# A change to a kernel

A Trainium2 kernel in raw Bass. Each change is traced through the code before it is run; then its result is given, and at the end why.

## The inputs

From the reference program:

~~~python
D_MODEL = 1024
BATCH = 1
SEQ = 1024
DEPTH = 2
GRID_W = 64
CTX_LEN = 256
N_MIXERS = 3
HEAD_DIM = 64
ROT_FREQS = HEAD_DIM // 4
ROPE_THETA = 10000.0
Q_BLOCK = 128
DIFF_HEADS = D_MODEL // (2 * HEAD_DIM)
DIFF_V_DIM = 2 * HEAD_DIM
SWA_Q_HEADS = D_MODEL // HEAD_DIM
SWA_KV_HEADS = 4
SWA_GROUP = SWA_Q_HEADS // SWA_KV_HEADS
WINDOW = 128
FOURIER_GROUPS = 4
FOURIER_GROUP_DIM = D_MODEL // FOURIER_GROUPS
N_GROUPS = 4
EXPERTS_PER_GROUP = 8
N_EXPERTS = N_GROUPS * EXPERTS_PER_GROUP
TOP_K = 2
D_EXPERT = 512
MOE_BLOCK = 128
EPS = 1e-6
NEG_INF = -1e30
kernel_name = 'hybrid_diffusion_trunk_diffattn_swa_fnet_hmoe'
_drawn_inputs = setup_inputs
def setup_inputs(seed: int = 0) -> dict:
    key = jax.random.key(seed)
    ks = iter(jax.random.split(key, 40))
    def nrm(shape, scale):
        return scale * jax.random.normal(next(ks), shape, jnp.float32)
    d = D_MODEL
    n_a = len(range(0, DEPTH, N_MIXERS))
    n_b = len(range(1, DEPTH, N_MIXERS))
    n_f = len(range(2, DEPTH, N_MIXERS))
    return {
        'x': nrm((BATCH, SEQ, d), 1.0),
        'c': nrm((BATCH, d), 1.0),
        'ctx': nrm((BATCH, CTX_LEN, d), 1.0),
        'c_ctx': nrm((d,), 1.0),
        'ada_w': nrm((DEPTH, d, 6 * d), 0.5 * d ** -0.5),
        'ada_b': nrm((DEPTH, 6 * d), 0.02),
        'norm1_g': 1.0 + nrm((DEPTH, d), 0.05),
        'norm2_g': 1.0 + nrm((DEPTH, d), 0.05),
        'a_wqkv': nrm((n_a, d, 3 * DIFF_HEADS * 2 * HEAD_DIM), d ** -0.5),
        'a_wo': nrm((n_a, DIFF_HEADS * DIFF_V_DIM, d), (DIFF_HEADS * DIFF_V_DIM) ** -0.5),
        'a_q_norm': 1.0 + nrm((n_a, HEAD_DIM), 0.05),
        'a_k_norm': 1.0 + nrm((n_a, HEAD_DIM), 0.05),
        'a_lambda_q1': nrm((n_a, HEAD_DIM), 0.1),
        'a_lambda_k1': nrm((n_a, HEAD_DIM), 0.1),
        'a_lambda_q2': nrm((n_a, HEAD_DIM), 0.1),
        'a_lambda_k2': nrm((n_a, HEAD_DIM), 0.1),
        'a_subln_g': 1.0 + nrm((n_a, DIFF_V_DIM), 0.05),
        'b_wqkv': nrm((n_b, d, (SWA_Q_HEADS + 2 * SWA_KV_HEADS) * HEAD_DIM), d ** -0.5),
        'b_wo': nrm((n_b, SWA_Q_HEADS * HEAD_DIM, d), (SWA_Q_HEADS * HEAD_DIM) ** -0.5),
        'b_q_norm': 1.0 + nrm((n_b, HEAD_DIM), 0.05),
        'b_k_norm': 1.0 + nrm((n_b, HEAD_DIM), 0.05),
        'b_sink': nrm((n_b, SWA_Q_HEADS), 0.5),
        'f_wo': nrm((n_f, d, d), d ** -0.5),
        'r_w1': nrm((DEPTH, d, N_GROUPS), d ** -0.5),
        'r_b1': nrm((DEPTH, N_GROUPS), 0.01),
        'r_w2': nrm((DEPTH, N_GROUPS, d, EXPERTS_PER_GROUP), d ** -0.5),
        'r_b2': nrm((DEPTH, N_GROUPS, EXPERTS_PER_GROUP), 0.01),
        'e_w13': nrm((DEPTH, N_EXPERTS, d, 2 * D_EXPERT), d ** -0.5),
        'e_w2': nrm((DEPTH, N_EXPERTS, D_EXPERT, d), D_EXPERT ** -0.5),
    }
def setup_inputs(seed=0):
    import zlib
    import numpy as np
    out = dict(_drawn_inputs(seed))
    spreads = {}
    factors = {'norm1_g': 4.963,
     'a_q_norm': 8.0,
     'a_k_norm': 8.0,
     'a_lambda_q1': 4.972,
     'a_lambda_q2': 8.0,
     'a_lambda_k2': 4.891,
     'a_subln_g': 3.336,
     'b_q_norm': 8.0,
     'b_k_norm': 8.0,
     'b_sink': 8.0,
     'r_b1': 8.0,
     'r_b2': 8.0}
    for name, (base, spread) in spreads.items():
        noise = np.random.default_rng([zlib.crc32(name.encode()), seed]).standard_normal(out[name].shape)
        drawn = base * np.exp(spread * noise) if base else spread * noise
        out[name] = __import__('jax').numpy.asarray(drawn.astype(out[name].dtype))
    for name, factor in factors.items():
        out[name] = (out[name] * factor).astype(out[name].dtype)
    return out
~~~

## The kernel

This version passes the check below. Parts that the changes do not touch are left out, as marked.

~~~python
import math
import concourse.bass as bass
from concourse import mybir
F32 = mybir.dt.float32
BF16 = mybir.dt.bfloat16
F32R = mybir.dt.float32r
I32 = mybir.dt.int32
ALU = mybir.AluOpType
ACT = mybir.ActivationFunctionType
AX = mybir.AxisListType.X
P = 128
D = 1024
KD = D // P
SEQ, CTX = 1024, 256
TX, TC = SEQ // P, CTX // P
TA = TX + TC
NTOK = SEQ + CTX
HALF = 512
# ... lines 19 to 22 left out
NG, EPG = 4, 8
NE = NG * EPG
# ... lines 25 to 30 left out
TILES = [TA, TX]
C_ID, C_TRI, C_IOTA, C_PREV, C_NEXT = 0, 128, 256, 384, 512
# ... lines 33 to 35 left out
def build(nc, x, c, ctx, c_ctx, ada_w, ada_b, norm1_g, norm2_g, a_wqkv, a_wo, a_q_norm, a_k_norm,
          a_lambda_q1, a_lambda_k1, a_lambda_q2, a_lambda_k2, a_subln_g, b_wqkv, b_wo, b_q_norm,
          b_k_norm, b_sink, r_w1, r_b1, r_w2, r_b2, e_w13, e_w2, consts, out):
    ds = bass.ds
# ... lines 40 to 42 left out
    mod_d = dram("mod_d", [2, 2, 6 * D])
    qk_d = dram("qk_d", [16, 2, P, NTOK])
    v_d = dram("v_d", [NTOK, 256])
    o_d = dram("o_d", [TA, P, D])
    xs_d = dram("xs_d", [NTOK, D])
    h2_d = dram("h2_d", [NTOK, D])
# ... lines 49 to 52 left out
    ident = cst[:, C_ID:C_ID + P]
# ... lines 54 to 59 left out
    neghalf = sb("neghalf", [P, TA * 2])
# ... lines 61 to 68 left out
    wrt = sb("wrt", [P, 2, KD, NG + NE])
    brt = sb("brt", [P, 2, NG + NE])
    colw = sb("colw", [P, 40])
    mod_a = sb("mod_a", [P, 2, KD])
    mod_b = sb("mod_b", [P, 2, KD])
    logits = sb("logits", [P, TA, NG + NE])
    wsel = sb("wsel", [P, 2, TA])
    rowtab = sb("rowtab", [P, NBT], I32)
    toktab = sb("toktab", [P, NBT], I32)
# ... lines 78 to 87 stand in the diff
            self.at += (size + 63) // 64 * 64
            assert self.at <= limit, (self.tag, name, self.at, limit)
            return t
    psum = nc.alloc_psum_tensor("psum", [P, 8, HALF], F32)
    def sem(name):
        return nc.alloc_semaphore(name)
    s_phase = sem("s_phase")
    phases = {}
    def phase_end(eng):
        phases[eng] = phases.get(eng, 0) + 1
        eng.drain().then_inc(s_phase, 1)
        eng.wait_ge(s_phase, 5 * phases[eng])
    class Chain:
        def __init__(self, name):
            self.sem, self.base, self.n = sem(name), 0, 0
        def link(self, eng, ins):
            self.n += 1
            ins.then_inc(self.sem, 1)
            eng.wait_ge(self.sem, self.base + self.n)
        def trips(self, eng, n, body):
            if n == 1:
                return body(0)
            start, self.n = self.base + self.n, 0
            per = None
            with eng.Fori(0, n) as i:
                per = self.per_trip
                self.base, self.n = start + i * per, 0
                body(i)
                assert self.n == per, (self.n, per)
            self.base, self.n = start + n * per, 0
    dvec, actc, poolc = Chain("s_dve_chain"), Chain("s_act_chain"), Chain("s_pool_chain")
    def trips(eng, n, body, chain=None, links=0):
        if chain is None:
            if n == 1:
                return body(0)
            with eng.Fori(0, n) as i:
                body(i)
            return
        chain.per_trip = links
        chain.trips(eng, n, body)
    s_settled = sem("s_settled")
    def settled(eng, s, value):
        eng.wait_ge(s, value)
        if not isinstance(value, int):
            eng.sem_inc(s_settled, 1)
# ... lines 133 to 137 left out
    A = Arena("ada")
# ... lines 139 to 145 left out
    def sp_setup(sp):
# ... lines 147 to 151 left out
        for l in range(2):
            wv = ada_w[l].rearrange("(k p) n -> p k n", p=P)
            def body(i):
                for par in range(2):
                    n = 2 * i + par
                    sp.wait_ge(s_adafree, l * NCH + n + 1)
                    sp.dma_start(adaw[:, par], wv[:, :, ds(n * HALF, HALF)]).then_inc(s_adaw[par], 16)
                    sp.dma_start(adab[:, par], ada_b[l:l + 1, ds(n * HALF, HALF)].broadcast_to([2, HALF])).then_inc(s_adaw[par], 16)
            trips(sp, NCH // 2, body)
    def act_small_loads(act):
# ... lines 162 to 165 left out
        for dst, src in vecs:
            act.dma_start(dst, src.broadcast_to([P, HD])).then_inc(s_small, 16)
            n += 16
        act.dma_start(sinks[:, :], b_sink.broadcast_to([P, 16])).then_inc(s_small, 16)
        act.dma_start(subg[:, :], a_subln_g.rearrange("o e -> e o")).then_inc(s_small, 16)
        n += 32
        for l in range(2):
            act.dma_start(wrt[:, l, :, 0:NG], r_w1[l].rearrange("(k p) g -> p k g", p=P)).then_inc(s_small, 16)
            act.dma_start(brt[:, l, 0:NG], r_b1[l:l + 1, :].broadcast_to([P, NG])).then_inc(s_small, 16)
            act.dma_start(brt[:, l, NG:], r_b2[l:l + 1].rearrange("o g e -> o (g e)").broadcast_to([P, NE])).then_inc(s_small, 16)
            n += 48
            for g in range(NG):
                act.dma_start(wrt[:, l, :, NG + g * EPG:NG + (g + 1) * EPG],
                              r_w2[l, g].rearrange("(k p) e -> p k e", p=P)).then_inc(s_small, 16)
                n += 16
        return n
    n_small = 16 * (8 + 2 + 2 * (3 + NG))
    def act_setup(act):
        assert act_small_loads(act) == n_small
        act.wait_ge(s_ct, 1)
        nc.scalar.activation(cs[:, :, :], psum[:, 0, 0:16].rearrange("p (s k) -> p s k", s=2), ACT.Silu).then_inc(s_cs, 1)
        act.sem_inc(s_adaput[0], 16)
        act.sem_inc(s_adaput[1], 16)
        for l in range(2):
            def body(i):
                for par in range(2):
                    n = 2 * i + par
                    act.wait_ge(s_adafree, l * NCH + n + 3)
                    act.dma_start(mod_d[l, :, ds(n * HALF, HALF)], adar[:, par]).then_inc(s_adaput[par], 16)
            trips(act, NCH // 2, body)
        for par in range(2):
# ... lines 197 to 200 left out
    def pe_setup(pe):
        pe.wait_ge(s_const, 16)
        pe.wait_ge(s_crow, 32)
        nc.tensor.transpose(psum[:, 0, 0:16], crow[:, :], ident[0:16, 0:16]).then_inc(s_ct, 1)
        pe.wait_ge(s_cs, 1)
        for l in range(2):
            def body(i):
                for par in range(2):
                    n = 2 * i + par
                    pe.wait_ge(s_adaw[par], 16 + 32 * (l * NCH // 2 + i + 1))
                    pe.wait_ge(s_adafree, l * NCH + n + 1)
                    for k in range(KD):
                        ins = nc.tensor.matmul(psum[0:2, 1 + par, :], cs[:, :, k], adaw[:, par, k], start=(k == 0), stop=(k == KD - 1))
                    ins.then_inc(s_adaacc, 1)
# ... lines 215 to 221 left out
            def body(i):
                for par in range(2):
                    n = 2 * i + par
                    dve.wait_ge(s_adaacc, l * NCH + n + 1)
                    dve.wait_ge(s_adaw[par], 16 + 32 * (l * NCH // 2 + i + 1))
                    dve.wait_ge(s_adaput[par], 16 + 16 * (l * NCH // 2 + i))
                    nc.vector.tensor_tensor(adar[:, par], psum[0:2, 1 + par, :], adab[:, par], ALU.add).then_inc(s_adafree, 1)
# ... lines 229 to 244 left out
    s_pxfree, s_pss, s_prs = sem("s_pxfree"), sem("s_pss"), sem("s_prs")
# ... lines 246 to 254 left out
    A = Arena("prep", after_hT)
# ... lines 256 to 259 left out
    pss = A("ss", [P, 2])
    prs = A("rs", [P, 2])
# ... lines 262 to 288 left out
        for T0, src, nt, s, r0 in sources(l):
# ... lines 290 to 292 left out
            def body(i):
                for par in range(2):
                    t = 2 * i + par
                    sp.wait_ge(s_pxfree, T0 + t + 1)
                    sp.dma_start(pxt[:, par], src[ds(t * P, P), :]).then_inc(s_px[par], 16)
                    if l:
                        sp.dma_start(py2[:, par], y_d[ds(2 * r0 + t * 2 * P, 2 * P), :].rearrange("(p c) n -> p c n", c=2)).then_inc(s_px[par], 16)
# ... lines 300 to 302 left out
    def act_prep(act, l):
        for T0, src, nt, s, r0 in sources(l):
            def body(i):
                for par in range(2):
# ... lines 307 to 310 left out
                    else:
                        act.wait_ge(s_pu, T - TA + 1)
                        act.dma_start(xs_d[ds(r0 + t * P, P), :], pxt[:, par]).then_inc(s_pst[par], 16)
                    act.wait_ge(s_pxn, T + 1)
                    nc.scalar.activation(psq[:, par], pxt[:, par], ACT.Square, scale=1 / 32, accum_out=pss[:, par:par + 1]).then_inc(s_pss, 1)
                for par in range(2):
                    t = 2 * i + par
                    act.wait_ge(s_ptp, T0 + t + 1)
                    for k in range(4):
                        ins = nc.scalar.activation(hT[:, k, ds(t * P + s * SEQ, P)], psum[:, 2 * par, k * P:(k + 1) * P], ACT.Identity,
                                                   bias=mod_b[:, s, k:k + 1], scale=mod_a[:, s, k:k + 1])
                    ins.then_inc(s_pta, 1)
            act.wait_ge(s_colt, 2 + 2 * l)
            trips(act, nt // 2, body)
# ... lines 325 to 331 stand in the diff
    def pool_prep(pool, l):
        for T0, src, nt, s, r0 in sources(l):
# ... lines 334 to 340 stand in the diff
        dvec.link(dve, nc.vector.tensor_scalar(ut, yt[:, 0], wt[:, 0:1], None, ALU.mult))
        dvec.link(dve, nc.vector.scalar_tensor_tensor(ut, yt[:, 1], wt[:, 1:2], ut, ALU.mult, ALU.add))
        dvec.link(dve, nc.vector.tensor_tensor(ut, ut, g2, ALU.mult))
        return nc.vector.tensor_tensor(xt, xt, ut, ALU.add)
    def dve_prep(dve, l):
        if l == 0:
            dve.sem_inc(s_pxfree, 2)
            dve.sem_inc(s_ptd, 2)
        dve_cols(dve, l)
        for T0, src, nt, s, r0 in sources(l):
# ... lines 351 to 383 left out
        for T0, src, nt, s, r0 in sources(l):
            def body(i):
                for par in range(2):
                    T = T0 + 2 * i + par
                    pe.wait_ge(s_pxn, T + 3)
                    pe.wait_ge(s_pta, T + 1)
                    pe.wait_ge(s_ptd, T + 1)
                    for k in range(KD):
                        ins = nc.tensor.transpose(psum[:, 2 * par + k // 4, (k % 4) * P:(k % 4 + 1) * P], pxn[:, par, k * P:(k + 1) * P], ident)
                    ins.then_inc(s_ptp, 1)
# ... lines 394 to 396 left out
    s_qsq, s_qms, s_qrs, s_qxn, s_qt2 = sem("s_qsq"), sem("s_qms"), sem("s_qrs"), sem("s_qxn"), sem("s_qt2")
# ... lines 398 to 402 left out
    A = Arena("qkv", Q.at)
# ... lines 404 to 406 left out
    qms = A("ms", [P, 2, 8])
    qrs = A("rs", [P, 2, 8])
# ... lines 409 to 436 left out
    def pe_qkv(pe, l):
        if l == 0:
            pe.sem_inc(s_qwfree, 2)
        for ntrip, nch, nt, kind, heads, U0, R0, C0 in SECTIONS[l]:
            def body(i):
                def transposes(j):
                    R = R0 + nch * nt * i + j
# ... lines 444 to 466 left out
    def act_qkv(act, l):
# ... lines 468 to 471 left out
        for ntrip, nch, nt, kind, heads, U0, R0, C0 in SECTIONS[l]:
            def body(i):
                def evac(j):
                    R = R0 + nch * nt * i + j
# ... lines 476 to 483 left out
                for j in range(nch * nt):
                    U = U0 + nch * nt * i + j
                    act.wait_ge(s_qacc, U + 1)
                    if kind == "v":
                        nc.scalar.activation(V[:, j % nt, (j // nt) * HALF:(j // nt + 1) * HALF], psum[:, j % 2, :], ACT.Copy).then_inc(s_qaccfree, 1)
                    if kind == "kv":
                        nc.scalar.activation(vstg[:, j, :], psum[:, j % 2, 256:512], ACT.Copy).then_inc(s_vev, 1)
                    if heads:
                        nc.scalar.activation(qsq[:, j % 2, 0:heads * HD], psum[:, j % 2, 0:heads * HD], ACT.Square, scale=1 / 8).then_inc(s_qsq, 1)
# ... lines 493 to 497 left out
        for par in range(2):
            act.wait_ge(s_qst[par], 16 + 32 * [40, 66][l] // 2)
    def pool_qkv(pool, l):
        settled(pool, s_rope, l + 1)
        for ntrip, nch, nt, kind, heads, U0, R0, C0 in SECTIONS[l]:
            if not heads:
                continue
            def body(i):
                which = i if l == 0 else int(kind == "kv")
# ... lines 507 to 513 stand in the diff
                    for b in range(2):
                        for a in range(2):
                            o = a * 32 + b * 16
                            if isinstance(which, int):
                                sn = rope[:, which, 1, t, o:o + 16].unsqueeze(1).broadcast_to([P, heads, 16])
# ... lines 519 to 523 left out
    def dve_qkv(dve, l):
        dvec.link(dve, nc.vector.tensor_scalar(gains[:, 2 * l], gains[:, 2 * l], SCALE, None, ALU.mult))
        for w in range(2):
# ... lines 527 to 531 left out
            dst = rope[:, w, 1].rearrange("p t (a b f) -> p t a b f", a=2, b=2)
# ... lines 533 to 538 left out
        for ntrip, nch, nt, kind, heads, U0, R0, C0 in SECTIONS[l]:
            if not heads:
                continue
            def body(i):
                which = i if l == 0 else int(kind == "kv")
                n = heads * HD
                def low(j):
                    R, m = R0 + nch * nt * i + j, heads // 2 * P
# ... lines 547 to 549 left out
                for j in range(nch * nt):
                    R = R0 + nch * nt * i + j
# ... lines 552 to 558 left out
                    nc.vector.tensor_tensor(xn3, psum[:, par, 0:n].rearrange("p (h d) -> p h d", d=HD),
                                            qrs[:, par, 0:heads].unsqueeze(2).broadcast_to([P, heads, HD]), ALU.mult).then_inc(s_qxn, 1)
                    dve.wait_ge(s_qxn, R + 1)
                    dve.sem_inc(s_qaccfree, 1)
# ... lines 563 to 568 left out
                    dve.wait_ge(s_qt2, R + 1)
                    dve.wait_ge(s_qtr, R - 1 + 2)
                    nc.vector.tensor_tensor(qrot[:, par, 0:n], qt1[:, par, 0:n], qt2[:, par, 0:n], ALU.add).then_inc(s_qrot, 1)
                low(nch * nt - 1)
            if l == 0:
                dve.sem_inc(s_qtr, 2)
                dve.sem_inc(s_qev, 2)
            trips(dve, ntrip, body, dvec, nch * nt)
    s_kt = sem("s_kt")
    s_aq = [sem("s_aq0"), sem("s_aq1")]
    s_score, s_nmax, s_exp = sem("s_score"), sem("s_nmax"), sem("s_exp")
    s_mix, s_b6, s_b7, s_b6free, s_b7free = sem("s_mix"), sem("s_b6"), sem("s_b7"), sem("s_b6free"), sem("s_b7free")
    s_sumsq, s_fac, s_facdone, s_sinkexp = sem("s_sumsq"), sem("s_fac"), sem("s_facdone"), sem("s_sinkexp")
# ... lines 582 to 588 stand in the diff
    vw = B("vw", [P, 2, 3, 256])
    es = B("es", [P, 2, 2])
    A = Arena("att", max(A.at, B.at))
    aq = A("q", [P, 2, 2, 4, 2, P], F32R)
    prob = A("prob", [P, 2 * NTOK])
# ... lines 594 to 598 left out
    rden = A("rden", [P, 2, 2])
# ... lines 600 to 602 left out
    ssq = A("ssq", [P, 2, 1])
    fac = A("fac", [P, 2, 1])
    on = A("on", [P, 2, P])
    oTs = A("oTs", [P, 2, KD, P])
    KWID = CTX + 3 * P
    def probs(l, j, m, lo, hi):
        at = m * NTOK if l == 0 else (2 * (j % 2) + m) * KWID
        return prob[:, at + lo:at + hi]
# ... lines 611 to 635 left out
    for l, ntrip, t0, kinds, nblk in [(0, TX // 2, 0, ("all", "all"), (10, 10)), (0, 1, TX, ("ctx", "ctx"), (2, 2)),
                                      (1, 1, 0, ("first", "last"), (4, 4)), (1, TX // 2 - 1, 1, ("mid", "mid"), (5, 5))]:
        plan = Plan(l, kinds, nblk, (u6, u7, units))
# ... lines 639 to 642 left out
    def at(plan, i):
# ... lines 644 to 646 left out
    def win_no(plan, i):
        return pair_no(plan, i) - (PARTS[0][1] + PARTS[1][1])
    def sp_att(sp, l):
# ... lines 650 to 658 left out
        for pl, ntrip, t0, kinds, nblk, plan in PARTS:
            if pl != l:
                continue
            def body(i):
                for par in range(2):
                    t = tile_of(t0, kinds, i, par)
                    if l:
                        sp.wait_ge(s_winfree, 2 * win_no(plan, i) + par + 1)
# ... lines 667 to 669 left out
                        sp.dma_start(vw[:, par, 0:w, :], v_d[ds(lo * P, w * P), :].rearrange("(b p) n -> p b n", p=P)).then_inc(s_win[par], 16)
                    for half in range(2):
                        sp.wait_ge(s_score, 8 * (4 * pair_no(plan, i) + 2 * par + half) + 8)
                        src = qk_d[4 * half:4 * half + 4, :, :, ds(t * P, P)]
                        for rows in range(2):
                            for m in range(2):
# ... lines 676 to 699 stand in the diff
            pe.sem_inc(s_score, 16)
        pe.wait_ge(s_kt, 64 if l == 0 else 144)
        for pl, ntrip, t0, kinds, nblk, plan in PARTS:
            if pl != l:
                continue
            def body(i):
                b6, b7, u0 = at(plan, i)
                def scores(j, m):
# ... lines 708 to 710 left out
                    if l and h == 0 and m == 0:
                        pe.wait_ge(s_win[par], 80 * (win_no(plan, i) + 1))
                    pe.wait_ge(s_exp, 2 * (u0 + j) + m + 1)
# ... lines 714 to 743 left out
                def turn(j, bank, lo, hi, extra=None):
                    for b in range(lo, hi):
                        ins = nc.tensor.transpose(psum[:, bank, (b - lo) * P:(b - lo + 1) * P], block(j, b), ident)
                    if extra is not None:
                        ins = nc.tensor.transpose(psum[:, bank, 3 * P:4 * P], on[:, extra % 2], ident)
                    ins.then_inc(s_b6 if bank == 6 else s_b7, 1)
# ... lines 750 to 785 left out
    def act_att(act, l):
        for pl, ntrip, t0, kinds, nblk, plan in PARTS:
            if pl != l:
                continue
            def body(i):
                b6, b7, u0 = at(plan, i)
                def expo(j, m):
                    width = nblk[j // 8] * P
# ... lines 794 to 845 left out
        for par in range(2):
            act.wait_ge(s_ost[par], 16 + 16 * sum(p[1] for p in PARTS if p[0] <= l))
    def dve_att(dve, l):
        for pl, ntrip, t0, kinds, nblk, plan in PARTS:
            if pl != l:
                continue
            def body(i):
                b6, b7, u0 = at(plan, i)
                def peak(j, m):
                    width = nblk[j // 8] * P
                    score = psum[:, 3 * m:3 * m + 3, :].rearrange("p b n -> p (b n)")[:, 0:width]
                    dve.wait_ge(s_score, 2 * (u0 + j) + m + 1 + 16)
                    if l == 0:
                        nc.vector.reduce_max(nmax[:, j % 2, m:m + 1], score, AX, negate=True).then_inc(s_nmax, 1)
                    else:
                        h = 2 * (j % 8) + m
                        dvec.link(dve, nc.vector.reduce_max(mx[:, j % 2, m:m + 1], score, AX, negate=True))
                        nc.vector.tensor_tensor(nmax[:, j % 2, m:m + 1], mx[:, j % 2, m:m + 1], negsink[:, h:h + 1], ALU.min).then_inc(s_nmax, 1)
                def weigh(j):
                    width = nblk[j // 8] * P
                    q = j % 2
# ... lines 867 to 873 stand in the diff
                    dvec.link(dve, nc.vector.scalar_tensor_tensor(coef[:, q], den[:, q, 0:1], neglam[:, 0:1], rden[:, q, 1:2], ALU.mult, ALU.mult))
                    nc.vector.scalar_tensor_tensor(mix[:, q, 0:width], probs(l, j, 1, 0, width), coef[:, q], probs(l, j, 0, 0, width), ALU.mult, ALU.add).then_inc(s_mix, 1)
                def factor(j):
                    q = j % 2
                    dvec.link(dve, nc.vector.scalar_tensor_tensor(epsum[:, q], den[:, q, 0:1], EPS, den[:, q, 0:1], ALU.mult, ALU.mult))
                    dve.wait_ge(s_sumsq, u0 + j + 1)
                    nc.vector.scalar_tensor_tensor(ssq[:, q], ssq[:, q], 1 / P, epsum[:, q], ALU.mult, ALU.add).then_inc(s_fac, 1)
                def finish(j):
                    q = j % 2
                    dve.wait_ge(s_b7, b7 + plan.use7[j, "o"] + 1)
                    if l == 0:
                        dve.wait_ge(s_facdone, u0 + j + 1)
                        nc.vector.tensor_scalar(on[:, q], psum[:, 7, 0:P], fac[:, q], None, ALU.mult).then_inc(s_b7free, 1)
# ... lines 887 to 895 left out
                for j in range(16):
# ... lines 897 to 903 left out
                        peak(j + 1, 1)
                    if l == 0:
                        factor(j)
                    if j < 15:
                        weigh(j + 1)
# ... lines 909 to 915 stand in the diff
    s_h2t, s_h2ta, s_h2td, s_rl, s_rld = [sem(n) for n in ("s_h2t", "s_h2ta", "s_h2td", "s_rl", "s_rld")]
    s_x1st = [sem("s_x1st0"), sem("s_x1st1")]
    s_h2st = [sem("s_h2st0"), sem("s_h2st1")]
# ... lines 919 to 925 stand in the diff
    xsq = A("sq", [P, 2, D])
    xss = A("ss", [P, 2])
    xrs = A("rs", [P, 2])
# ... lines 929 to 1061 stand in the diff
    ru = A("ru", [P, TA, 16])
    re = A("re", [P, TA, 8, NE])
    pre = A("pre", [P, TA, NE])
    tot = A("tot", [P, NE])
    er = A("er", [P, 8, NE])
    eri = A("eri", [P, 2, NE], I32)
# ... lines 1068 to 1075 left out
        nt = TILES[l]
# ... lines 1077 to 1156 left out
        nt = TILES[l]
# ... lines 1158 to 1162 left out
        nt = TILES[l]
# ... lines 1164 to 1176 left out
        sem(n) for n in ("s_sil", "s_hh", "s_ht", "s_hta", "s_htd", "s_yb", "s_ya", "s_yd", "s_ys")]
    s_idx, s_xz = sem("s_idx"), sem("s_xz")
    A = Arena("moe")
# ... lines 1180 to 1195 left out
        before = counts.get((eng, 0), 0)
        counts[eng, l] = n
        return before, n
    def moe_loop(eng, l, body, chain=None):
        before, n = blocks(eng, l)
# ... lines 1201 to 1209 left out
        def body(b, B):
            e = sp.value_load(exptab[0:1, ds(b, 1)], min_val=0, max_val=NE - 1)
            par = b % 2
            settled(sp, s_g, 16 * B + 16)
            settled(sp, s_gup, B + 1)
            sp.dma_start(wg[:, ds(par, 1)].rearrange("p o k f -> p (o k) f"), w13v[:, ds(e, 1), :, 0:DE].rearrange("p o k f -> p (o k) f")).then_inc(s_g, 16)
            settled(sp, s_u, 16 * B + 16)
            settled(sp, s_upp, B + 1)
            sp.dma_start(wu[:, ds(par, 1)].rearrange("p o k f -> p (o k) f"), w13v[:, ds(e, 1), :, DE:].rearrange("p o k f -> p (o k) f")).then_inc(s_u, 16)
            settled(sp, s_w2, 16 * B + 16)
            settled(sp, s_yb, B + 1)
            sp.dma_start(w2[:, ds(par, 1)].rearrange("p o k f -> p (o k) f"), w2v[:, ds(e, 1), :, :].rearrange("p o k f -> p (o k) f")).then_inc(s_w2, 16)
# ... lines 1222 to 1229 left out
        before = counts.get((pool, 0), 0)
# ... lines 1231 to 1243 left out
        def body(b, B):
            pass_on(B + l + 1)
            gather(b + 2, 2 * (B + l) + 2)
            settled(pool, s_ys, 16 * B + 16)
            pool.sem_inc(s_yfree, 1)
            nc.gpsimd.tensor_copy(sidx[:, :], rowtab[:, ds(b, 1)]).then_inc(s_idx, 1)
            settled(pool, s_idx, 2 * (B + l) + 4)
            settled(pool, s_ya, B + 1)
            settled(pool, s_yd, B + 1)
            pool.indirect_dma_start(y_d, bass.IndirectOffsetOnAxis(sidx[:, :], 0), yo[:, :], None,
                                    bounds_check=2 * NTOK - 1, oob_is_err=False).then_inc(s_ys, 16)
# ... lines 1255 to 1258 left out
        before = counts.get((pe, 0), 0)
# ... lines 1260 to 1302 left out
        before = counts.get((act, 0), 0)
# ... lines 1304 to 1307 left out
        def body(b, B):
            act.wait_ge(s_gup, B + 3)
            nc.scalar.activation(sg[:, :], psum[:, 0, :], ACT.Silu).then_inc(s_sil, 1)
            act.wait_ge(s_upp, B + 3)
            take_x(B, B + l + 3)
            act.wait_ge(s_ht, 2 * B + 2)
            nc.scalar.activation(hT2[:, 2:4, :], psum[:, 1, 0:256].rearrange("p (b n) -> p b n", b=2), ACT.Copy).then_inc(s_hta, 1)
            act.wait_ge(s_yb, B + 3)
            act.wait_ge(s_yfree, B + 1)
            nc.scalar.activation(yo[:, HALF:], psum[:, 7, :], ACT.Copy).then_inc(s_ya, 1)
        moe_loop(act, l, body)
    def dve_moe(dve, l):
        before = counts.get((dve, 0), 0)
# ... lines 1321 to 1324 left out
        def body(b, B):
            dve.wait_ge(s_sil, B + 1)
            for h in range(2):
                if h == 0:
                    dve.wait_ge(s_uph, B + 1)
                else:
                    dve.wait_ge(s_upp, B + 3)
                nc.vector.tensor_tensor(hh[:, h * 256:(h + 1) * 256], psum[:, 1 + h, 0:256], sg[:, h * 256:(h + 1) * 256], ALU.mult).then_inc(s_hh, 1)
            take_x(B + l + 3)
            dve.wait_ge(s_ht, 2 * B + 1)
            nc.vector.tensor_copy(hT2[:, 0:2, :], psum[:, 5, 0:256].rearrange("p (b n) -> p b n", b=2)).then_inc(s_htd, 1)
            dve.wait_ge(s_yb, B + 3)
            dve.wait_ge(s_yfree, B + 1)
            nc.vector.tensor_copy(yo[:, 0:HALF], psum[:, 6, :]).then_inc(s_yd, 1)
# ... lines 1339 to 1341 left out
    A = Arena("last")
# ... lines 1343 to 1351 left out
        def body(i):
            for par in range(2):
                t = 2 * i + par
                sp.wait_ge(s_fst[par], 16 * i + 16)
                sp.dma_start(fx[:, par], xs_d[ds(t * P, P), :]).then_inc(s_fin[par], 16)
                sp.dma_start(fy[:, par], y_d[ds(t * 2 * P, 2 * P), :].rearrange("(p c) n -> p c n", c=2)).then_inc(s_fin[par], 16)
# ... lines 1358 to 1360 left out
        def body(i):
            for par in range(2):
                t = 2 * i + par
                dve.wait_ge(s_fin[par], 32 * (i + 1))
                dve_combine(dve, par, t, 0, fx[:, par], fy[:, par], fu[:, par], fw[:, par], fg[:, :]).then_inc(s_fx, 1)
        trips(dve, TX // 2, body, dvec, 8)
    def act_last(act):
        def body(i):
            for par in range(2):
                t = 2 * i + par
                act.wait_ge(s_fx, t + 1)
                act.dma_start(out[0, ds(t * P, P), :], fx[:, par]).then_inc(s_fst[par], 16)
        trips(act, TX // 2, body)
        for par in range(2):
# ... lines 1375 to 1467 left out
~~~

## The check

Each version is built for the chip and then run in the instruction-level simulator with its race detector on. The run must end, and the outputs must be finite and agree with the reference within bounds. A version can fail by a data race, a semaphore race, a deadlock, NaN or inf, wrong values, a read of memory that it has not written, or a refusal by the build. The simulator fills memory that was never written with NaN and refuses most reads of bytes that still belong to an earlier tile.

## Change 1, to the kernel above

~~~diff
--- before.py
+++ after.py
@@ -78,10 +78,11 @@
     exptab = sb("exptab", [P, NBT], I32)
     blkcount = sb("blkcount", [P, 2], I32)
     arena0 = nc.sbuf_base
+    arena0_at = (arena0 + 63) // 64 * 64
     limit = nc.sbuf_usable_end
     class Arena:
         def __init__(self, tag, at=None):
-            self.tag, self.at = tag, at or (arena0 + 63) // 64 * 64
+            self.tag, self.at = tag, at or arena0_at
         def __call__(self, name, shape, dt=F32):
             size = (4 if dt != BF16 else 2) * math.prod(shape[1:])
             t = nc.alloc_sbuf_tensor_at(f"{self.tag}_{name}", shape, dt, offset=self.at)
@@ -325,7 +326,7 @@
         if l:
             for par in range(2):
                 act.wait_ge(s_pst[par], 16 * (TA // 2))
-    def pool_rstd(pool, i, dst, src, half, ready, request):
+    def pool_rstd(pool, dst, src, half, ready, request):
         settled(pool, *request)
         poolc.link(pool, nc.gpsimd.tensor_scalar(src, src, EPS, None, ALU.add))
         nc.gpsimd.tensor_tensor(dst, src, half, ALU.pow).then_inc(ready, 1)
@@ -334,7 +335,7 @@
             def body(i):
                 for par in range(2):
                     T = T0 + 2 * i + par
-                    pool_rstd(pool, i, prs[:, par:par + 1], pss[:, par:par + 1], neghalf[:, 0:1], s_prs, (s_pss, T + 1))
+                    pool_rstd(pool, prs[:, par:par + 1], pss[:, par:par + 1], neghalf[:, 0:1], s_prs, (s_pss, T + 1))
             trips(pool, nt // 2, body, poolc, 2)
     def dve_combine(dve, par, t, s, xt, yt, ut, wt, g2, done=None):
         dvec.link(dve, nc.vector.tensor_copy(wt, wsel[:, :, ds(t + s * TX, 1)].rearrange("p c o -> p (c o)")))
@@ -507,7 +508,7 @@
                 for j in range(nch * nt):
                     R = R0 + nch * nt * i + j
                     t, par = j % nt, j % 2
-                    pool_rstd(pool, i, qrs[:, par, 0:heads], qms[:, par, 0:heads], neghalf[:, 0:heads], s_qrs, (s_qms, R + 1))
+                    pool_rstd(pool, qrs[:, par, 0:heads], qms[:, par, 0:heads], neghalf[:, 0:heads], s_qrs, (s_qms, R + 1))
                     settled(pool, s_qxn, R + 1)
                     src = qxn[:, par, 0:heads * HD].rearrange("p (h a b f) -> p h a b f", a=2, b=2, f=16)
                     dst = qt2[:, par, 0:heads * HD].rearrange("p (h a b f) -> p h a b f", a=2, b=2, f=16)
@@ -582,7 +583,7 @@
     s_ost = [sem("s_ost0"), sem("s_ost1")]
     A = Arena("att0", after_V)
     kT = A("kT", [P, 2 * KD, NTOK], F32R)
-    B = Arena("att1")
+    B = Arena("att1", arena0_at + 4 * KD * D)
     kc = B("kc", [P, 4, CTX], F32R)
     vc = B("vc", [P, TC, 256])
     kw = B("kw", [P, 2, 4, 3 * P], F32R)
@@ -676,24 +677,19 @@
                                 sp.dma_start(aq[64 * rows:64 * rows + 64, half, m].bitcast(F32).rearrange("d u x n -> d (u x) n"),
                                              src[:, :, 64 * m:64 * m + 64, :].rearrange("u x d n -> d (u x) n")).then_inc(s_aq[half], 16)
             trips(sp, ntrip, body)
+        if l:
+            load_wo(sp, l)
     def pool_att(pool, l):
         for pl, ntrip, t0, kinds, nblk, plan in PARTS:
-            if pl != l:
+            if pl != l or l:
                 continue
             def body(i):
                 u0 = at(plan, i)[2]
                 for j in range(16):
-                    if l == 0:
-                        settled(pool, s_fac, u0 + j + 1)
-                        nc.gpsimd.tensor_tensor(fac[:, j % 2], ssq[:, j % 2], neghalf[:, 0:1], ALU.pow).then_inc(s_facdone, 1)
-                    else:
-                        settled(pool, s_rden, 16 * win_no(plan, i) + j + 1)
-                        for m in range(2):
-                            p = probs(l, j, m, 0, nblk[j // 8] * P)
-                            ins = nc.gpsimd.tensor_scalar(p, p, rden[:, j % 2, m:m + 1], None, ALU.mult)
-                        ins.then_inc(s_mix, 1)
+                    settled(pool, s_fac, u0 + j + 1)
+                    nc.gpsimd.tensor_tensor(fac[:, j % 2], ssq[:, j % 2], neghalf[:, 0:1], ALU.pow).then_inc(s_facdone, 1)
             trips(pool, ntrip, body)
-    s_rden, s_winfree, s_win = sem("s_rden"), sem("s_winfree"), [sem("s_win0"), sem("s_win1")]
+    s_winfree, s_win = sem("s_winfree"), [sem("s_win0"), sem("s_win1")]
     def pe_att(pe, l):
         if l == 0:
             pe.sem_inc(s_winfree, 2)
@@ -867,7 +863,11 @@
                     if l:
                         dve.wait_ge(s_sinkexp, 2 * (16 * win_no(plan, i) + j) + 2)
                         dvec.link(dve, nc.vector.tensor_tensor(rden[:, q], den[:, q], es[:, q], ALU.add))
-                        nc.vector.reciprocal(rden[:, q], rden[:, q]).then_inc(s_rden, 1)
+                        dvec.link(dve, nc.vector.reciprocal(rden[:, q], rden[:, q]))
+                        for m in range(2):
+                            p = probs(l, j, m, 0, width)
+                            ins = nc.vector.tensor_scalar(p, p, rden[:, q, m:m + 1], None, ALU.mult)
+                        ins.then_inc(s_mix, 1)
                         return
                     dve.wait_ge(s_exp, 2 * (u0 + j) + 2 + 2)
                     dvec.link(dve, nc.vector.reciprocal(rden[:, q, 1:2], den[:, q, 1:2]))
@@ -909,7 +909,7 @@
                     finish(j)
             if l == 0 and t0 == 0:
                 dve.sem_inc(s_b7free, 1)
-            trips(dve, ntrip, body, dvec, 16 * 3)
+            trips(dve, ntrip, body, dvec, 16 * (3 + l))
     s_pw = sem("s_pw")
     s_pin = [sem("s_pin0"), sem("s_pin1")]
     s_pinfree, s_y, s_x1, s_x1ss, s_x1rs, s_h, s_h2 = [sem(n) for n in ("s_pinfree", "s_y", "s_x1", "s_x1ss", "s_x1rs", "s_h", "s_h2")]
@@ -919,7 +919,7 @@
     s_bc, s_bcd = sem("s_bc"), sem("s_bcd")
     A = Arena("post")
     wo = A("wo", [P, KD, D])
-    bc = A("bc", [P, 4, D])
+    bc = A("bc", [P, 2, 4, D])
     oT = A("oT", [P, 2, KD, P])
     xt = A("xt", [P, 2, D])
     x1 = A("x1", [P, 2, D])
@@ -929,133 +929,143 @@
     hm = A("hm", [P, 2, D])
     h2 = A("h2", [P, 2, D])
     h2T = A("h2T", [P, 2, KD, P])
-    POST = [[(0, TX, 0), (TX, TC, 1)], [(TA, TX, 0)]]
+    def post_steps(eng, l, step, chain=None, links=0):
+        step(0, 0)
+        step(1, 1)
+        def body(i):
+            for par in range(2):
+                step(2 * i + 2 + par, par)
+        trips(eng, TX // 2 - 1, body, chain, 2 * links)
+        for t in range(TX, TILES[l]):
+            step(t, t % 2)
+    def load_wo(sp, l):
+        for n in range(2):
+            sp.dma_start(wo[:, :, n * HALF:(n + 1) * HALF], [a_wo, b_wo][l][0, :, n * HALF:(n + 1) * HALF].rearrange("(k p) n -> p k n", p=P)).then_inc(s_pw, 16)
     def sp_post(sp, l):
-        sp.dma_start(wo[:, :, :], [a_wo, b_wo][l][0].rearrange("(k p) n -> p k n", p=P)).then_inc(s_pw, 16)
-        for T0, nt, s in POST[l]:
-            if T0:
-                sp.wait_ge(s_h2, T0)
-            for n, src in enumerate([mod_d[l, s:s + 1, 2 * D:3 * D], mod_d[l, s:s + 1, 3 * D:4 * D],
-                                     mod_d[l, s:s + 1, 4 * D:5 * D], norm2_g[l:l + 1, :]]):
-                sp.dma_start(bc[:, n], src.broadcast_to([P, D])).then_inc(s_bc, 16)
-            def body(i):
-                for par in range(2):
-                    T = T0 + 2 * i + par
-                    t = T - TA * l
-                    src = x[0, ds(t * P, P), :] if l == 0 and s == 0 else (ctx[0, ds((t - TX) * P, P), :] if l == 0 else xs_d[ds(t * P, P), :])
-                    sp.wait_ge(s_pinfree, T + 1)
-                    sp.dma_start(oT[:, par].rearrange("p k n -> p (k n)"), o_d[ds(t, 1)].rearrange("o p n -> p (o n)")).then_inc(s_pin[par], 16)
-                    sp.dma_start(xt[:, par], src).then_inc(s_pin[par], 16)
-            trips(sp, nt // 2, body)
+        def step(t, par):
+            T = TA * l + t
+            if l:
+                src = xs_d[ds(t * P, P), :]
+            else:
+                src = ctx[0, (t - TX) * P:(t - TX + 1) * P, :] if isinstance(t, int) and t >= TX else x[0, ds(t * P, P), :]
+            sp.wait_ge(s_pinfree, T + 1)
+            sp.dma_start(oT[:, par].rearrange("p k n -> p (k n)"), o_d[ds(t, 1)].rearrange("o p n -> p (o n)")).then_inc(s_pin[par], 16)
+            sp.dma_start(xt[:, par], src).then_inc(s_pin[par], 16)
+            if l == 0 and isinstance(t, int) and t == 0:
+                load_wo(sp, l)
+        post_steps(sp, l, step)
+    def pin_count(T, par):
+        return 16 * (T - par + 2)
     def pe_post(pe, l):
-        pe.wait_ge(s_pw, 16 * (l + 1))
-        for T0, nt, s in POST[l]:
-            def body(i):
-                def turn(par):
-                    T = T0 + 2 * i + par
-                    pe.wait_ge(s_h2, T + 1)
-                    pe.wait_ge(s_h2ta, T)
-                    pe.wait_ge(s_h2td, T)
-                    for k in range(KD):
-                        ins = nc.tensor.transpose(psum[:, 4 + k // 4, (k % 4) * P:(k % 4 + 1) * P], h2[:, par, k * P:(k + 1) * P], ident)
-                    ins.then_inc(s_h2t, 1)
-                def route(par):
-                    T = T0 + 2 * i + par
-                    pe.wait_ge(s_h2ta, T + 1)
-                    pe.wait_ge(s_h2td, T + 1)
-                    pe.wait_ge(s_rld, T + 1)
-                    for k in range(KD):
-                        ins = nc.tensor.matmul(psum[:, 6 + par, 0:NG + NE], h2T[:, par, k, :], wrt[:, l, k, :], start=(k == 0), stop=(k == KD - 1))
-                    ins.then_inc(s_rl, 1)
-                for par in range(2):
-                    T = T0 + 2 * i + par
-                    pe.wait_ge(s_pin[par], 32 * (T0 // 2 + i + 1))
-                    pe.wait_ge(s_x1, T + 1)
-                    for n in range(2):
-                        for k in range(KD):
-                            ins = nc.tensor.matmul(psum[:, 2 * par + n, :], oT[:, par, k, :], wo[:, k, n * HALF:(n + 1) * HALF], start=(k == 0), stop=(k == KD - 1))
-                        if n == 1:
-                            ins.then_inc(s_y, 1)
-                        elif par:
-                            turn(0)
-                route(0)
-                turn(1)
-                route(1)
-            if l == 0 and T0 == 0:
-                pe.sem_inc(s_pinfree, 2)
-            trips(pe, nt // 2, body)
+        def turn(T, par):
+            pe.wait_ge(s_h2, T + 1)
+            pe.wait_ge(s_h2ta, T + 1)
+            pe.wait_ge(s_h2td, T + 1)
+            for k in range(KD):
+                ins = nc.tensor.transpose(psum[:, 4 + k // 4, (k % 4) * P:(k % 4 + 1) * P], h2[:, par, k * P:(k + 1) * P], ident)
+            ins.then_inc(s_h2t, 1)
+        def route(T, par):
+            pe.wait_ge(s_h2ta, T + 2)
+            pe.wait_ge(s_h2td, T + 2)
+            pe.wait_ge(s_rld, T + 1)
+            for k in range(KD):
+                ins = nc.tensor.matmul(psum[:, 6 + par, 0:NG + NE], h2T[:, par, k, :], wrt[:, l, k, :], start=(k == 0), stop=(k == KD - 1))
+            ins.then_inc(s_rl, 1)
+        def step(t, par):
+            T = TA * l + t
+            first = isinstance(t, int) and t < 2
+            pe.wait_ge(s_pin[par], pin_count(T, par))
+            pe.wait_ge(s_x1, T + 1)
+            for n in range(2):
+                if first:
+                    pe.wait_ge(s_pw, 32 * l + 16 * (n + 1))
+                for k in range(KD):
+                    ins = nc.tensor.matmul(psum[:, 2 * par + n, :], oT[:, par, k, :], wo[:, k, n * HALF:(n + 1) * HALF], start=(k == 0), stop=(k == KD - 1))
+                if n == 0 and not first:
+                    route(T - 2, par)
+            ins.then_inc(s_y, 1)
+            if not (first and t == 0):
+                turn(T - 1, 1 - par)
+        if l == 0:
+            pe.sem_inc(s_pinfree, 2)
+        post_steps(pe, l, step)
+        T = TA * l + TILES[l]
+        route(T - 2, 0)
+        turn(T - 1, 1)
+        route(T - 1, 1)
     def dve_post(dve, l):
         if l == 0:
             dve.sem_inc(s_x1, 2)
             dve.sem_inc(s_rld, 2)
-        for n, (T0, nt, s) in enumerate(POST[l]):
-            parts = n + len(POST[0]) * l
-            dve.wait_ge(s_bc, 64 * (parts + 1))
-            nc.vector.scalar_tensor_tensor(bc[:, 2], bc[:, 2], 1.0, bc[:, 3], ALU.add, ALU.mult).then_inc(s_bcd, 1)
-            dve.wait_ge(s_bcd, parts + 1)
-            def body(i):
-                def first(par):
-                    T = T0 + 2 * i + par
-                    dve.wait_ge(s_pin[par], 32 * (T0 // 2 + i + 1))
-                    dve.wait_ge(s_y, T + 1)
-                    dve.wait_ge(s_x1st[par], 16 * (T0 // 2 + i + 1))
-                    y = psum[:, 2 * par:2 * par + 2, :].rearrange("p b n -> p (b n)")
-                    dvec.link(dve, nc.vector.tensor_tensor(x1[:, par], y, bc[:, 0], ALU.mult))
-                    dvec.link(dve, nc.vector.tensor_tensor(x1[:, par], x1[:, par], xt[:, par], ALU.add))
-                    dve.sem_inc(s_x1, 1)
-                    dve.sem_inc(s_pinfree, 1)
-                    dve.wait_ge(s_x1rs, T + 1)
-                    nc.vector.scalar_tensor_tensor(hm[:, par], x1[:, par], xrs[:, par:par + 1], bc[:, 2], ALU.mult, ALU.mult).then_inc(s_h, 1)
-                def second(par):
-                    T = T0 + 2 * i + par
-                    dve.wait_ge(s_h2t, T + 1)
-                    nc.vector.tensor_copy(h2T[:, par, 4:8, :], psum[:, 5, :].rearrange("p (b n) -> p b n", b=4)).then_inc(s_h2td, 1)
-                def third(par):
-                    T = T0 + 2 * i + par
-                    dve.wait_ge(s_rl, T + 1)
-                    nc.vector.tensor_tensor(logits[:, ds(T - TA * l, 1), :].rearrange("p o n -> p (o n)"), psum[:, 6 + par, 0:NG + NE], brt[:, l, :], ALU.add).then_inc(s_rld, 1)
-                first(0)
-                second(0)
-                first(1)
-                third(0)
-                second(1)
-                third(1)
-            trips(dve, nt // 2, body, dvec, 4)
+            dve.sem_inc(s_h2td, 1)
+        def upper(T, par):
+            dve.wait_ge(s_h2t, T + 1)
+            nc.vector.tensor_copy(h2T[:, par, 4:8, :], psum[:, 5, :].rearrange("p (b n) -> p b n", b=4)).then_inc(s_h2td, 1)
+        def logit(t, par):
+            T = TA * l + t
+            dve.wait_ge(s_rl, T + 1)
+            nc.vector.tensor_tensor(logits[:, ds(t, 1), :].rearrange("p o n -> p (o n)"), psum[:, 6 + par, 0:NG + NE], brt[:, l, :], ALU.add).then_inc(s_rld, 1)
+        def step(t, par):
+            T = TA * l + t
+            s = int(isinstance(t, int) and t >= TX)
+            begin = isinstance(t, int) and t in (0, TX)
+            if begin:
+                dve.wait_ge(s_bc, 64 * (1 + s + 2 * l))
+                nc.vector.scalar_tensor_tensor(bc[:, s, 2], bc[:, s, 2], 1.0, bc[:, s, 3], ALU.add, ALU.mult).then_inc(s_bcd, 1)
+            dve.wait_ge(s_pin[par], pin_count(T, par))
+            dve.wait_ge(s_y, T + 1)
+            dve.wait_ge(s_x1st[par], 8 * (T - par + 2))
+            y = psum[:, 2 * par:2 * par + 2, :].rearrange("p b n -> p (b n)")
+            dvec.link(dve, nc.vector.tensor_tensor(x1[:, par], y, bc[:, s, 0], ALU.mult))
+            dvec.link(dve, nc.vector.tensor_tensor(x1[:, par], x1[:, par], xt[:, par], ALU.add))
+            dve.sem_inc(s_x1, 1)
+            dve.sem_inc(s_pinfree, 1)
+            later = not (isinstance(t, int) and t == 0)
+            if later:
+                upper(T - 1, 1 - par)
+            if begin:
+                dve.wait_ge(s_bcd, 1 + s + 2 * l)
+            dve.wait_ge(s_x1rs, T + 1)
+            nc.vector.scalar_tensor_tensor(hm[:, par], x1[:, par], xrs[:, par:par + 1], bc[:, s, 2], ALU.mult, ALU.mult).then_inc(s_h, 1)
+            if later:
+                logit(t - 1, 1 - par)
+        post_steps(dve, l, step, dvec, 2)
+        upper(TA * l + TILES[l] - 1, 1)
+        logit(TILES[l] - 1, 1)
     def act_post(act, l):
         if l == 0:
             for s in s_x1st + s_h2st:
                 act.sem_inc(s, 16)
-        for T0, nt, s in POST[l]:
-            def body(i):
-                def first(par):
-                    T = T0 + 2 * i + par
-                    t = T - TA * l
-                    act.wait_ge(s_x1, T + 3)
-                    act.dma_start(xs_d[ds(t * P, P), :], x1[:, par]).then_inc(s_x1st[par], 16)
-                    nc.scalar.activation(xsq[:, par], x1[:, par], ACT.Square, scale=1 / 32, accum_out=xss[:, par:par + 1]).then_inc(s_x1ss, 1)
-                    act.wait_ge(s_h2, T + 1)
-                    act.dma_start(h2_d[ds(t * P, P), :], h2[:, par]).then_inc(s_h2st[par], 16)
-                def second(par):
-                    T = T0 + 2 * i + par
-                    act.wait_ge(s_h2t, T + 1)
-                    nc.scalar.activation(h2T[:, par, 0:4, :], psum[:, 4, :].rearrange("p (b n) -> p b n", b=4), ACT.Copy).then_inc(s_h2ta, 1)
-                first(0)
-                second(0)
-                first(1)
-                second(1)
-            trips(act, nt // 2, body)
+            act.sem_inc(s_h2ta, 1)
+        for s in range(2 - l):
+            for n, src in enumerate([mod_d[l, s:s + 1, 2 * D:3 * D], mod_d[l, s:s + 1, 3 * D:4 * D],
+                                     mod_d[l, s:s + 1, 4 * D:5 * D], norm2_g[l:l + 1, :]]):
+                act.dma_start(bc[:, s, n], src.broadcast_to([P, D])).then_inc(s_bc, 16)
+        def lower(t, par):
+            T = TA * l + t
+            act.wait_ge(s_h2t, T + 1)
+            nc.scalar.activation(h2T[:, par, 0:4, :], psum[:, 4, :].rearrange("p (b n) -> p b n", b=4), ACT.Copy).then_inc(s_h2ta, 1)
+            act.dma_start(h2_d[ds(t * P, P), :], h2[:, par]).then_inc(s_h2st[par], 16)
+        def step(t, par):
+            T = TA * l + t
+            act.wait_ge(s_x1, T + 3)
+            nc.scalar.activation(xsq[:, par], x1[:, par], ACT.Square, scale=1 / 32, accum_out=xss[:, par:par + 1]).then_inc(s_x1ss, 1)
+            act.dma_start(xs_d[ds(t * P, P), :], x1[:, par]).then_inc(s_x1st[par], 16)
+            if not (isinstance(t, int) and t == 0):
+                lower(t - 1, 1 - par)
+        post_steps(act, l, step)
+        lower(TILES[l] - 1, 1)
         for s in s_x1st + s_h2st:
             act.wait_ge(s, 16 + 16 * (TA // 2 if l == 0 else (TA + TX) // 2))
     def pool_post(pool, l):
-        for n, (T0, nt, s) in enumerate(POST[l]):
-            def body(i):
-                for par in range(2):
-                    T = T0 + 2 * i + par
-                    pool_rstd(pool, i, xrs[:, par:par + 1], xss[:, par:par + 1], neghalf[:, 0:1], s_x1rs, (s_x1ss, T + 1))
-                    settled(pool, s_h, T + 1)
-                    settled(pool, s_h2st[par], 16 * (T0 // 2 + i + 1))
-                    nc.gpsimd.tensor_tensor(h2[:, par], hm[:, par], bc[:, 1], ALU.add).then_inc(s_h2, 1)
-            trips(pool, nt // 2, body, poolc, 2)
+        def step(t, par):
+            T = TA * l + t
+            s = int(isinstance(t, int) and t >= TX)
+            pool_rstd(pool, xrs[:, par:par + 1], xss[:, par:par + 1], neghalf[:, 0:1], s_x1rs, (s_x1ss, T + 1))
+            settled(pool, s_h, T + 1)
+            settled(pool, s_h2st[par], 8 * (T - par + 2))
+            nc.gpsimd.tensor_tensor(h2[:, par], hm[:, par], bc[:, s, 1], ALU.add).then_inc(s_h2, 1)
+        post_steps(pool, l, step, poolc, 1)
     s_rt, s_rta, s_rtp, s_rtm = sem("s_rt"), sem("s_rta"), sem("s_rtp"), sem("s_rtm")
     A = Arena("route")
     rg = A("rg", [P, TA, 8, NG])
~~~

### Trace

1. Hunks in order.
 - `arena0_at` names the aligned arena start.
 - `pool_rstd` loses its unused `i`; the prep, qkv and post calls follow.
 - Arena `att1` starts `4 * KD * D` = 32768 bytes higher.
 - `sp_att` calls `load_wo` for l = 1.
 - `pool_att` is idle for l = 1. Its `prob` scaling moves to `weigh` on VectorE, `s_rden` is dropped, and the link count becomes `16 * (3 + l)`.
 - `bc` doubles to `[P, 2, 4, D]`.
 - The post phase is rewritten as per-tile steps, touching `s_pw`, `s_bc`, `s_bcd`, `s_pin`, `s_x1`, `s_h2t*`, `s_rl`, `s_rld` and PSUM banks 0-7.
 - `wo` is loaded as two column halves, and the `bc` loads move to the ACT queue.

2. Does the early `wo` load hit live attention data? `wo` is first in arena `post`, 8*1024*4 = 32768 bytes from `arena0_at`. `B` now starts exactly at its end, and `kc`, `vc`, `kw`, `vw`, `es` take 4096+2048+12288+6144+64 = 24640 bytes, so `B` ends at offset 57408. `kT` alone takes 81920 bytes past `after_V`, so `max(A.at, B.at)` does not rise. In layer 1 the printed attention code uses `kc/vc/kw/vw` and arena `att`, all above `wo`. The old `att1` occupied the low bytes in this phase, so nothing printed overlaps.

3. Is the moved scaling ordered? `weigh` waits `s_sinkexp`, links `rden`, links the reciprocal, then scales `probs(l, j, m, 0, width)` in place and raises `s_mix` once on the second instruction. Width is `nblk[j // 8] * P`, as on the pool. The pool's wait on `s_rden` is replaced by the dvec link on the reciprocal. Links per j are two in `peak`, one for the sum and one for the reciprocal: 4, so 64 per trip equals `16 * (3 + 1)`. Layer 0 keeps 48. The operands are SBUF with a `[P,1]` scalar, legal on VectorE. The lines in which ACT writes `prob` are left out; the old path began from the same `s_sinkexp` wait.

4. Do the post counts fit? `pin_count` gives T=0: 32, T=1: 32, T=2: 64, T=9: 160, T=10: 192; each slot gets 32 per tile, and ten tiles of layer 0 give 160 per slot. The `s_x1st` wait gives T=0: 16, T=2: 32, T=10: 96 = 16 + 5*16. `s_h2st` uses the same formula. `s_bcd` values are 1, 2, 3. Chain links are 2 per step on VectorE and 1 on Pool, doubled for a two-tile trip. These agree.

5. Can the skewed pipeline deadlock? At T=1 VectorE ends with `logit(0)`, waiting `s_rl` 1. PE raises it in `route(0)` inside step 2, after waiting `s_x1` 3 (2 seeds plus tile 0) and pin data freed by tile 0. Both are available while VectorE stands in step 1. `turn(0)` runs in PE step 1 after `s_y` is raised, and VectorE's `upper(0)` follows its use of that `s_y`. In the middle, at T=5, `logit(4)` needs `route(4)` in PE step 6, which needs `s_x1` 7 = 2 + 5, tiles 0-4 done. At the end of layer 0 the tail runs `route(8)`, `turn(9)`, `route(9)`, meeting `logit(8)`, `upper(9)`, `logit(9)`. No cycle appears.

6. Are the buffers reused safely? `h2T[par]` for T is written after `turn(T)`, which PE issues after `route(T-2)`; the Trainium skill's TensorE page says matmuls complete in program order. Banks 4 and 5 wait for `s_h2ta`/`s_h2td` at T+1, seeded with 1. Banks 6+par wait for `s_rld` T+1, meaning `logit(T-2)`. `h2[par]` waits for its store, issued only after `s_h2t`, so the transpose has read it too. `hm`, `xrs` and `xss` are closed through `s_h`, `s_x1rs` and `s_x1`.

7. Does the post arena fit? `wo` and `bc` take 32768 each and seven further 8192-byte buffers take 57344: 122880 plus small ones. Arena `att` starts above `after_V + 81920` and adds `aq` (16384) and more, so a 16384-byte growth is no likely overflow; the exact total cannot be formed.

8. Does PE's wait on the first half of `wo` prove that half has landed? `load_wo` issues, for n = 0 and 1, `dma_start(wo[:, :, n * HALF:...]).then_inc(s_pw, 16)` with nothing between them. PE waits `32 * l + 16 * (n + 1)`: 16 for the first half in layer 0. Both DMAs are in flight on one semaphore. The skill's DMA page says each completion arrives as up to 16 separate +1 steps from independent engines, and that two DMAs in flight sharing one semaphore can satisfy the first threshold with the later one's increments. For instance, 10 steps from half 0 plus 6 from half 1 make 16, with six engines' share of half 0 still missing. The next line, `nc.tensor.matmul(..., wo[:, k, 0:HALF])`, then reads it. Issue order on SP's queue does not help, since completion is not FIFO per issuing engine. The old code had one DMA per layer and waited for its full 16.

9. Does another line close it at T=0? The other waits before that matmul are `s_pin[0]` at 32 and `s_x1` at 1. The `s_pin` DMAs are separate and issued before `load_wo`; they say nothing of `wo`. In layer 1 the loads start in `sp_att`, and PE's wait is 48. `phase_end` drains SP, but no printed wait on `s_pw` there covers the DMA completions. The question stays open in both layers.

10. Is `s_bc` the same? In layer 0 `act_post` issues eight loads back to back, each +16, while VectorE waits 64 at t=0, then uses `bc[:, 0, 2]` and `bc[:, 0, 3]`. Increments of the four s=1 loads can meet that 64. The removed code had `if T0: sp.wait_ge(s_h2, T0)` before the second set, which kept only four in flight; that wait is gone. A second instance.

11. Weighing: arena, counts, pipeline order and attention scaling hold. The two partial-count waits, `s_bc` at 64 and `s_pw` at 16, can each be met by differing sets of DMA increments. The hazard is in the wait itself, so the forecast is a semaphore race, ahead of the possible stale read of `wo` or `bc` it would permit. A detector that treats DMAs of one queue as completing in order would let it through.

Verdict before the run: it fails with a semaphore race (chance of passing: 25 in 100).

### Result

The version failed with a semaphore race.

~~~text
SemaphoreRace: PE (I-6138) waits for semaphore $171 s_pw >= 16, which can be met by SP (I-559) (incremented it to 16) and also by SP (I-560) (incremented it to 32): on hardware the wait may pass after either.
~~~

## Trying a fix

Step 8 found it: `load_wo` puts both halves, SP I-559 and I-560, in flight on `s_pw`, so PE I-6138's wait for 16 can be met by either. Each half needs its own semaphore. Step 10's `s_bc` has the same slip and needs one semaphore per set.

~~~diff
--- before.py
+++ after.py
@@ -911,5 +911,5 @@
                 dve.sem_inc(s_b7free, 1)
             trips(dve, ntrip, body, dvec, 16 * (3 + l))
-    s_pw = sem("s_pw")
+    s_pw = [sem("s_pw0"), sem("s_pw1")]
     s_pin = [sem("s_pin0"), sem("s_pin1")]
     s_pinfree, s_y, s_x1, s_x1ss, s_x1rs, s_h, s_h2 = [sem(n) for n in ("s_pinfree", "s_y", "s_x1", "s_x1ss", "s_x1rs", "s_h", "s_h2")]
@@ -917,5 +917,5 @@
     s_x1st = [sem("s_x1st0"), sem("s_x1st1")]
     s_h2st = [sem("s_h2st0"), sem("s_h2st1")]
-    s_bc, s_bcd = sem("s_bc"), sem("s_bcd")
+    s_bc, s_bcd = [sem("s_bc0"), sem("s_bc1")], sem("s_bcd")
     A = Arena("post")
     wo = A("wo", [P, KD, D])
@@ -941,5 +941,5 @@
     def load_wo(sp, l):
         for n in range(2):
-            sp.dma_start(wo[:, :, n * HALF:(n + 1) * HALF], [a_wo, b_wo][l][0, :, n * HALF:(n + 1) * HALF].rearrange("(k p) n -> p k n", p=P)).then_inc(s_pw, 16)
+            sp.dma_start(wo[:, :, n * HALF:(n + 1) * HALF], [a_wo, b_wo][l][0, :, n * HALF:(n + 1) * HALF].rearrange("(k p) n -> p k n", p=P)).then_inc(s_pw[n], 16)
     def sp_post(sp, l):
         def step(t, par):
@@ -979,5 +979,5 @@
             for n in range(2):
                 if first:
-                    pe.wait_ge(s_pw, 32 * l + 16 * (n + 1))
+                    pe.wait_ge(s_pw[n], 16 * (l + 1))
                 for k in range(KD):
                     ins = nc.tensor.matmul(psum[:, 2 * par + n, :], oT[:, par, k, :], wo[:, k, n * HALF:(n + 1) * HALF], start=(k == 0), stop=(k == KD - 1))
@@ -1011,5 +1011,5 @@
             begin = isinstance(t, int) and t in (0, TX)
             if begin:
-                dve.wait_ge(s_bc, 64 * (1 + s + 2 * l))
+                dve.wait_ge(s_bc[s], 64 * (1 + l))
                 nc.vector.scalar_tensor_tensor(bc[:, s, 2], bc[:, s, 2], 1.0, bc[:, s, 3], ALU.add, ALU.mult).then_inc(s_bcd, 1)
             dve.wait_ge(s_pin[par], pin_count(T, par))
@@ -1041,5 +1041,5 @@
             for n, src in enumerate([mod_d[l, s:s + 1, 2 * D:3 * D], mod_d[l, s:s + 1, 3 * D:4 * D],
                                      mod_d[l, s:s + 1, 4 * D:5 * D], norm2_g[l:l + 1, :]]):
-                act.dma_start(bc[:, s, n], src.broadcast_to([P, D])).then_inc(s_bc, 16)
+                act.dma_start(bc[:, s, n], src.broadcast_to([P, D])).then_inc(s_bc[s], 16)
         def lower(t, par):
             T = TA * l + t
~~~

Each `s_pw[n]` gets one completion per layer, 16 then 32. `s_bc[0]` gets 64 then 128 and `s_bc[1]` gets 64 once, so every wait needs all that was issued on its semaphore, and the phases keep the layers apart. Two more semaphores should fit. The main risk is a second race that this one hid in the rewritten post phase or in the scaling moved to VectorE; the printed counts and buffer reuse hold. Chance of passing: 82 in 100.

The patched version passed the check.

The run confirms that no wait on the split semaphores is ambiguous to the check, and that the hidden second race the forecast feared did not show; the patched version was not run on a chip. The patch cures the fault: both halves of `wo` and both sets of `bc` still load in flight together, at the price of two more semaphores. No run tested the `s_bc` hunks alone, so their need is read from the code, not proven.

## Why change 1 failed

The deciding rule, from the Trainium skill's DMA page, is that DMAs in flight on one semaphore can fill each other's count, so, where nothing orders the later load after the earlier one's completion or after the wait, a wait for less than the full count of both does not by itself show that the earlier one has landed. Before the change, `wo` was one DMA per layer, and `sp.wait_ge(s_h2, T0)` kept the second set of `bc` loads back. A chip would be exposed too: that page records stale reads on trn2 from such sharing. Not run on a chip.

The trace in hindsight. The forecast before the first run was right, and steps 8 and 10 decided it. Step 10's wait has the same form in layer 0, with eight loads in flight, but the message does not name it. In layer 1 one set of four loads meets a wait for all of them, so that wait was sound. Step 9 left layer 1 of `s_pw` open, and the repair covers it. Step 3 leaned on left-out lines for the writer of `prob`, and step 7 on a total that could not be formed; the patched version keeps both changes and passes, which supports them in the simulator.

To carry over. When one load is split into several DMAs, or a wait that kept two sets of loads apart is removed, check whether any wait uses a partial count of a semaphore that they share; where no other wait already shows the waiter that the earlier part has landed, each separately awaited part needs its own semaphore, unless the later part is issued only after the earlier part has landed or after the wait for it has passed.
